# A change to a kernel

A Trainium2 kernel in raw Bass. Each change is traced through the code before it is run; then its result is given, and at the end why.

## The inputs

From the reference program:

~~~python
D_MODEL = 2048
BATCH = 1
SEQ = 256
DEPTH = 1
CHUNK = 64
N_META = 16
LEAD_PAD = CHUNK - N_META
Q_BLOCK = 128
MIX_WIDTH = D_MODEL
RET_WIDTH = MIX_WIDTH // 2
MLA_WIDTH = MIX_WIDTH - RET_WIDTH
RET_HEADS = 8
RET_HEAD_DIM = RET_WIDTH // RET_HEADS
MLA_HEADS = 8
MLA_V_DIM = MLA_WIDTH // MLA_HEADS
MLA_NOPE_DIM = 128
MLA_ROPE_DIM = 64
Q_LORA = 512
KV_LORA = 256
MLA_QK_DIM = MLA_NOPE_DIM + MLA_ROPE_DIM
D_FF = 4 * D_MODEL
ROPE_BASE = 10000.0
EPS = 1e-6
IN_SIZES = [RET_WIDTH, RET_WIDTH, RET_WIDTH, RET_WIDTH, Q_LORA, KV_LORA, MLA_ROPE_DIM]
IN_WIDTH = int(sum(IN_SIZES))
IN_SPLITS = [int(v) for v in np.cumsum(IN_SIZES)[:-1]]
kernel_name = "hymba_retention_mla_streaming_block"
_drawn_inputs = setup_inputs
def setup_inputs(seed: int = 0) -> dict:
    key = jax.random.key(seed)
    ks = jax.random.split(key, 16)
    f32 = jnp.float32
    def w(k, shape, fan_in):
        return jax.random.normal(k, shape, f32) * (fan_in ** -0.5)
    def gain(k, shape):
        return 1.0 + 0.02 * jax.random.normal(k, shape, f32)
    return {
        "x": jax.random.normal(ks[0], (BATCH, SEQ, D_MODEL), f32),
        "meta_tokens": jax.random.normal(ks[1], (N_META, D_MODEL), f32),
        "norm_mix_g": gain(ks[2], (DEPTH, D_MODEL)),
        "w_in": w(ks[3], (DEPTH, D_MODEL, IN_WIDTH), D_MODEL),
        "ret_out_g": gain(ks[4], (DEPTH, RET_WIDTH)),
        "q_norm_g": gain(ks[5], (DEPTH, Q_LORA)),
        "w_uq": w(ks[6], (DEPTH, Q_LORA, MLA_HEADS * MLA_QK_DIM), Q_LORA),
        "kv_norm_g": gain(ks[7], (DEPTH, KV_LORA)),
        "w_uk": w(ks[8], (DEPTH, KV_LORA, MLA_HEADS * MLA_NOPE_DIM), KV_LORA),
        "w_uv": w(ks[9], (DEPTH, KV_LORA, MLA_HEADS * MLA_V_DIM), KV_LORA),
        "mla_out_g": gain(ks[10], (DEPTH, MLA_WIDTH)),
        "w_o": w(ks[11], (DEPTH, MIX_WIDTH, D_MODEL), MIX_WIDTH),
        "norm_mlp_g": gain(ks[12], (DEPTH, D_MODEL)),
        "w_up": w(ks[13], (DEPTH, D_MODEL, D_FF), D_MODEL),
        "w_down": w(ks[14], (DEPTH, D_FF, D_MODEL), D_FF),
        "final_norm_g": gain(ks[15], (D_MODEL,)),
    }
def setup_inputs(seed=0):
    import zlib
    import numpy as np
    out = dict(_drawn_inputs(seed))
    spreads = {}
    factors = {'ret_out_g': 8.0,
     'q_norm_g': 4.841,
     'kv_norm_g': 3.386,
     'mla_out_g': 4.997,
     'norm_mlp_g': 3.66,
     'final_norm_g': 2.751}
    for name, (base, spread) in spreads.items():
        noise = np.random.default_rng([zlib.crc32(name.encode()), seed]).standard_normal(out[name].shape)
        drawn = base * np.exp(spread * noise) if base else spread * noise
        out[name] = __import__('jax').numpy.asarray(drawn.astype(out[name].dtype))
    for name, factor in factors.items():
        out[name] = (out[name] * factor).astype(out[name].dtype)
    return out
~~~

## The kernel

This version passes the check below. Parts that the changes do not touch are left out, as marked.

~~~python
from contextlib import ExitStack
import numpy as np
import concourse.bass as bass
from concourse import mybir
F32 = mybir.dt.float32
F32R = mybir.dt.float32r
ALU = mybir.AluOpType
ACT = mybir.ActivationFunctionType
AX = mybir.AxisListType
P = 128
D = 2048
FRAMES = 256
META = 16
TOK = META + FRAMES
CHUNK = 64
HEADS = 8
HD = 128
NOPE, ROPE = 128, 64
QL, KVL = 512, 256
DFF = 8192
EPS = 1e-6
KT = D // P
W = KT * P
RAWS = 4
PLAN = [("kv", 0), ("kv", 1), *(("cq", k) for k in range(QL // P)), ("kr", 0), ("V", 0)]
for h in range(HEADS):
    PLAN += [("M", h // 2)] * (h % 2 == 0) + [("gate", h - 1)] * (h > 0) + [("q", h), ("k", h), ("v", h)]
PLAN += [("gate", HEADS - 1)]
CHUNK_OF = {name: c for c, name in enumerate(PLAN)}
BLOCK_OF = {name: b for b, name in enumerate(n for n in PLAN if n[0] not in "VM")}
# ... lines 31 to 38 stand in the diff
GROUP = 512
GROUPS = D // GROUP
PER_CHUNK = W // GROUP
HALF_D = SEG // 2
C_SEG = SEG + 2 * HALF_D
# ... lines 44 to 54 left out
PAIR_CHUNKS = [C_MLP + s * C_SEG + SEG + d for s in range(SEGS) for d, (kind, _) in enumerate(down_mix(s)) if kind == "pair"]
PAIR_OF = {c: i for i, c in enumerate(PAIR_CHUNKS)}
# ... lines 57 to 62 stand in the diff
M_R, M_K = 2 * QL, 3 * QL
K_ID, K_CEN, K_ONE, K_DIST, K_MASK, K_LG, K_COSR, K_SINR, K_COSM, K_SINM, K_EPS, K_SEL, K_TAIL = (
    0, 128, 256, 384, 896, 1312, 1320, 1592, 1864, 2136, 2432, 2433, 2435)
K_END = 2437
G_MIX, G_Q, G_KV, G_RET, G_MLA, G_MLP, G_FIN = 0, 16, 20, 22, 30, 38, 54
G_END = 70
# ... lines 69 to 76 left out
mla_s_ps mla_s mla_max mla_exp mla_inv mla_p pt_ps pt_m pt_f mla_o_ps mla_o mla_sq mla_ss mla_ss_ps mla_sd
mla_rstd mla_a mla_hi mla_lo
# ... lines 79 to 85 stand in the diff
w_0a w_0b w_0c w_1a w_1c part_hi part_lo""".split()
def hymba_block(nc, w_in, w_o, w_up, w_down, x_all, x_frames, gains_in, consts_in, gfin_in, out):
    ctx = ExitStack()
    with ctx:
        sem = {n: ctx.enter_context(nc.semaphore(n)) for n in EVENTS}
# ... lines 91 to 95 left out
        def place(name, shape, dt=F32):
            t = nc.alloc_sbuf_tensor_at(name, [P] + shape, dt, offset=here[0])
            size = 4
            for n in shape:
                size *= n
            here[0] += (size + 31) // 32 * 32
            return t
        raw = [place(f"raw{i}", [W]) for i in range(RAWS)]
        hi = [place(f"hi{i}", [W], F32R) for i in range(2)]
        lo = [place(f"lo{i}", [W], F32R) for i in range(2)]
        xs_at = here[0]
        xs = place("xs", [KT, 2 * TOK], F32R)
        hid_at = here[0]
        hid = place("hid", [2 * HEADS, 2 * TOK], F32R)
# ... lines 110 to 118 left out
        gate = place("gate", [FRAMES])
# ... lines 120 to 123 left out
        res = place("res", [TILES, D])
        half_at = here[0]
        half_b = [place(f"half_b{i}", [FRAMES]) for i in range(2)]
        gains = place("gains", [G_END])
# ... lines 128 to 130 left out
        rstdx = place("rstdx", [TOK])
        sum_sq = place("sum_sq", [FRAMES])
# ... lines 133 to 138 stand in the diff
        ones_r = place("ones_r", [P], F32R)
        mu = place("mu", [3])
        assert here[0] <= nc.sbuf_usable_end
        here[0] = hid_at + 2 * KT * TOK * 4
        mla_o = place("mla_o", [HEADS, FRAMES])
# ... lines 144 to 149 left out
        probs = place("probs", [SCORES])
        assert here[0] <= rest_at
# ... lines 152 to 158 stand in the diff
        x_sq = place("x_sq", [KT, TOK])
        here[0] = hid_at + HEADS * 2 * TOK * 4
# ... lines 161 to 174 left out
        pt_m = place("pt_m", [P])
# ... lines 176 to 190 left out
        gfin = place("gfin", [D])
# ... lines 192 to 212 left out
        fin_sq = place("fin_sq", [GROUP])
        here[0] = rstdx_at
        fin_ss = place("fin_ss", [TILES, GROUPS])
        fin_pre = place("fin_pre", [TILES])
# ... lines 217 to 222 left out
        def bank(name):
# ... lines 224 to 230 stand in the diff
        center = consts[:, K_CEN:K_CEN + P]
        ones = consts[:, K_ONE:K_ONE + P]
# ... lines 233 to 238 left out
        eps = consts[:, K_EPS:K_EPS + 1]
# ... lines 240 to 245 left out
        def gain(col):
            return gains[:, bass.ds(col, 1)]
# ... lines 248 to 262 left out
        def _(sp):
            def load(src, c, more=0):
                if c >= RAWS:
                    before = c - (RAWS_MLP if c >= C_MLP + RAWS_MLP else RAWS)
                    sp.wait_ge(sem["lo_ready"], 2 * before + 2 + 2 * more)
                    if before in PAIR_OF:
                        sp.wait_ge(sem["t_4"], PAIR_OF[before] + 1)
                sp.dma_start(raw[raw_of(c)][:], src).then_inc(raw_landed[raw_of(c)], 16)
# ... lines 271 to 288 left out
            sp.dma_start(consts[:], consts_in).then_inc(sem["consts_landed"], 16)
            load(w_in[6], 6)
            load(w_in[7], 7)
# ... lines 292 to 305 stand in the diff
                    load(w_up[SEG * s + j], c0 + j)
                for d in range(2 * HALF_D):
                    load(w_down[2 * HALF_D * s + d], c0 + SEG + d)
                    if s == SEGS - 1 and d == HALF_D:
                        sp.wait_ge(sem["chunk_used"], 2 * (c0 + SEG))
                        sp.dma_start(gfin[:], gfin_in).then_inc(sem["gfin"], 16)
# ... lines 312 to 315 left out
            sp.dma_start(out[:, 1, 0:ACT_SCALED], res[:, 1, 0:ACT_SCALED]).then_inc(sem["stored"], 16)
            sp.wait_ge(sem["fin_dve"], 4)
            sp.dma_start(out[:, 1, ACT_SCALED:], res[:, 1, ACT_SCALED:]).then_inc(sem["stored"], 16)
            sp.wait_ge(sem["stored"], 48)
        @block.tensor
# ... lines 321 to 327 stand in the diff
                    if n % 8 == 0:
                        pe.wait_ge(sem["lo_ready"], 2 * c + n // 8 + 1 + 2 * more)
                    if n == 0 and first and b >= 2:
                        pe.wait_ge(sem["acc_read"], b - 1 + bmore)
                    if ready is not None:
                        ready(k)
                    wh = hi[c % 2][:, k * P:k * P + P]
                    wl = lo[c % 2][:, k * P:k * P + P]
                    end = last and n == KT - 1
                    if end:
                        mm(a[:, FRAMES:], wl, hi_of(k), False, False)
# ... lines 339 to 346 stand in the diff
                return xs[:, k, META:TOK]
            def inside(steps):
                return lambda k: steps[k]() if k in steps else None
# ... lines 350 to 356 left out
            def narrow(name, ready=None):
                c, b = CHUNK_OF[name], BLOCK_OF[name]
                for k in range(KT):
                    if k % 8 == 0:
                        pe.wait_ge(sem["lo_ready"], 2 * c + k // 8 + 1)
                    if k == 0:
                        pe.wait_ge(sem["acc_read"], b - 1)
                    if ready is not None:
                        ready(k)
                    m = narrow_step(c, k, b)
                    if k % 8 == 7:
                        m.then_inc(sem["chunk_used"], 1)
# ... lines 369 to 376 left out
                        m.then_inc(sem["chunk_used"], 1)
                for c in range(2):
                    pe.wait_ge(sem["lo_ready"], 2 * c + 2)
# ... lines 380 to 384 left out
                            m.then_inc(sem["chunk_used"], 1)
                    m.then_inc(sem["chunk_used"], 1)
# ... lines 387 to 395 left out
                pe.wait_ge(sem["lo_ready"], 2 * c + 1)
# ... lines 397 to 403 left out
                m.then_inc(sem["chunk_used"], 1)
                pe.wait_ge(sem["lo_ready"], 2 * c + 2)
# ... lines 406 to 419 left out
                pe.wait_ge(sem["lo_ready"], 2 * c + 2)
# ... lines 421 to 444 left out
                                m.then_inc(sem["chunk_used"], 1)
# ... lines 446 to 453 left out
                pe.wait_ge(sem["mla_o"], h)
# ... lines 455 to 474 left out
                pe.wait_ge(sem["pt_m"], 2 * h + 2)
# ... lines 476 to 480 left out
                   True).then_inc(sem["mla_o_ps"], 1)
# ... lines 482 to 485 left out
                pe.wait_ge(sem["acc_read"], BLOCK_OF["v", g] + 1)
                pe.wait_ge(sem["qn_lo"], p + 1)
                if g:
                    pe.wait_ge(sem["ret_sd"], g)
# ... lines 490 to 504 left out
                   True).then_inc(sem["ret_o_ps"], 1)
            def ret_var(g):
                pe.wait_ge(sem["ones_r"], 1)
                pe.wait_ge(sem["ret_sq_hi"], g + 1)
                pe.wait_ge(sem["ret_sq_lo"], g + 1)
                mm(ps_y[:, 0:FRAMES], ones_r[:], sq_lo[:], True, False)
                mm(ps_y[:, 0:FRAMES], ones_r[:], sq_hi[:], False, True).then_inc(sem["var_ps"], 1)
# ... lines 512 to 528 left out
                mm(ps_kn[:, 0:FRAMES], ones, sum_sq[:]).then_inc(sem["mla_ss_ps"], 1)
            for h in range(HEADS):
# ... lines 531 to 546 left out
                if early:
                    mla_values(h)
                else:
# ... lines 550 to 589 stand in the diff
                elif s == SEGS - 1 and n % 2 == 0:
# ... lines 591 to 593 left out
                else:
                    assert t == 0
# ... lines 596 to 607 stand in the diff
                def mixed_act(n):
# ... lines 609 to 611 left out
                pe.wait_ge(sem["lo_ready"], 2 * c + 1)
# ... lines 613 to 620 left out
                pe.wait_ge(sem["lo_ready"], 2 * c + 2)
# ... lines 622 to 625 left out
                    pe.wait_ge(sem["acc_read"], B_MLP + SEG * (s + 1))
# ... lines 627 to 629 left out
            def quad_chunk(s, c, q, banks, firsts, lasts):
                for j in range(PER_CHUNK):
                    if j % 2 == 0:
                        pe.wait_ge(sem["lo_ready"], 2 * c + j // 2 + 1)
# ... lines 634 to 636 left out
                    if j % 2 == 1:
                        m.then_inc(sem["chunk_used"], 1)
            for s in range(SEGS):
                c0, b0 = C_MLP + s * C_SEG, B_MLP + s * SEG
                def m_parts(k):
                    pe.wait_ge(sem["m_lo"], k + 1)
# ... lines 643 to 656 stand in the diff
                    kind, n = mixes[d]
# ... lines 658 to 678 left out
                            pe.wait_ge(sem["lo_ready"], 2 * c + j // 2 + 1)
# ... lines 680 to 683 left out
        def _(act):
            def copy(o, i):
                return act.activation(o, i, ACT.Copy)
            def split_hi(c, part, more=0):
                if c >= C_END:
                    return
                if part == 0:
                    act.wait_ge(raw_landed[raw_of(c)], 16 * landings(c) + 4 * more)
                act.wait_ge(sem["chunk_used"], 2 * (c - 2) + part + 1 + 2 * more)
                if c in PAIR_OF and part == 1:
                    act.wait_ge(sem["t_2"], PAIR_OF[c] + 1)
                copy(halves(hi, c, part), raw_half(c, part)).then_inc(sem["hi_ready"], 1)
                if c in PAIR_OF and part == 1:
                    act.wait_ge(sem["t_4"], PAIR_OF[c] + 1)
                    act.wait_ge(sem["t_used"], PAIR_OF[c])
                    copy(t_hi[:], t_raw[:]).then_inc(sem["t_hi"], 1)
            def b_copy(c, w, more=0):
                act.wait_ge(sem["chunk_used"], 2 * c + 2 + 2 * more)
                return copy(half_b[w % 2][:], acc_of[0][:, FRAMES:]).then_inc(sem["half_b"], 1)
            acc_of = [None]
            def wide_block(c, b, w, more=0, ahead=True):
                acc_of[0] = acc[b % 2]
                if ahead:
                    split_hi(c + 2, 0, more)
                b_copy(c, w, more)
                if ahead:
                    split_hi(c + 2, 1, more)
            act.dma_start(gains[:], gains_in).then_inc(sem["gains_landed"], 16)
            act.dma_start(x_in[:, 0:2, :], x_all[:, 0:2, :]).then_inc(x_part[0], 16)
            act.wait_ge(sem["meta_pad"], 1)
# ... lines 714 to 721 left out
                                   scale=gain(G_MIX + k)).then_inc(sem["x_hi"], 1)
# ... lines 723 to 746 left out
            act.wait_ge(sem["acc_read"], 2)
# ... lines 748 to 751 left out
                act.wait_ge(sem["acc_read"], BLOCK_OF["cq", k] + 1)
# ... lines 753 to 773 left out
                act.wait_ge(sem["chunk_used"], 2 * c + 2)
                copy(plain[:], a[:, 0:TOK])
                copy(swapped_[0:64, :], a[64:128, 0:TOK])
                copy(swapped_[64:128, :], a[0:64, 0:TOK]).then_inc(sem["acc_read"], 1)
# ... lines 778 to 804 left out
                act.wait_ge(sem["chunk_used"], 2 * c + 2)
# ... lines 806 to 812 left out
                act.wait_ge(sem["acc_read"], BLOCK_OF["q", h] + 1)
# ... lines 814 to 824 left out
            def mla_turned(h):
                act.wait_ge(sem["pt_ps"], h + 1)
                for n in range(2):
                    act.activation(pt_m[0:2 * META, n * CHUNK:(n + 1) * CHUNK], ps_v[0:2 * META, CHUNK:P], ACT.Identity,
                                   scale=consts[0:2 * META, K_TAIL + n:K_TAIL + n + 1]).then_inc(sem["pt_m"], 1)
            def mla_square(h):
                act.wait_ge(sem["mla_o"], h + 1)
                act.activation(t2[:], mla_o[:, h, :], ACT.Square).then_inc(sem["mla_sq"], 1)
            def ret_decay(g):
                if g:
                    act.wait_ge(sem["ret_s"], 2 * g)
# ... lines 836 to 841 stand in the diff
            def ret_root(g):
                act.wait_ge(sem["var_ps"], g + 1)
                act.activation(z[:], ps_y[:, 0:FRAMES], ACT.Sqrt, bias=eps, scale=1.0 / HD).then_inc(sem["ret_sd"], 1)
            def ret_round(g):
                act.wait_ge(sem["ret_a"], g + 1)
                copy(hid[:, g, META:TOK], cen[:]).then_inc(sem["ret_hi"], 1)
            def gate_exp(g):
                act.wait_ge(sem["gate_z"], g + 1)
                act.activation(gate[:], gate_z[:], ACT.Exp, scale=-1.0).then_inc(sem["gate_exp"], 1)
            for h in range(HEADS):
# ... lines 852 to 873 left out
                if early:
                    mla_square(h)
                    split_hi(CHUNK_OF["v", h] + 2, 0)
# ... lines 877 to 887 stand in the diff
            acc_of[0] = acc[BLOCK_OF[LAST] % 2]
            def mla_round(k):
# ... lines 890 to 922 stand in the diff
            def read_out(s, g, names):
                for name in names:
                    copy(kept_of(g, name), prod[name][:]).then_inc(sem["p_read"], 1)
            def square(g, t):
# ... lines 927 to 931 left out
                    act.wait_ge(sem["fin_ss"], TILES * g + t)
                act.activation(fin_sq[:], res[:, t, g * GROUP:(g + 1) * GROUP], ACT.Square,
                               accum_out=fin_ss[:, t, g:g + 1]).then_inc(sem["fin_ss"], 1)
            for s in range(SEGS):
                c0, b0, w0 = C_MLP + s * C_SEG, B_MLP + s * SEG, W_MLP + s * SEG
                for j in range(SEG):
                    n = SEG * s + j
                    pair = (j - PLAIN) // 2
                    acc_of[0] = acc[(b0 + j) % 2]
# ... lines 941 to 951 stand in the diff
                        act.activation(sq[:], r[:], ACT.Square).then_inc(sem["up_sq"], 1)
                        act.activation(act_p[:, slot, 0:FRAMES], r[:], ACT.Square).then_inc(sem["up_hi"], 1)
                    elif s == SEGS - 1:
                        if pair == 0:
                            act.wait_ge(sem["merged"], 2 * STEPS * s)
                        act.activation(t2[:], r[:], ACT.Square).then_inc(sem["up_sq"], 1)
                        act.activation(act_x[:, pair, 0:FRAMES], r[:], ACT.Square).then_inc(sem["up_hi"], 1)
# ... lines 959 to 966 stand in the diff
                    split_hi(c + 2, 0)
                    if d == 0:
                        sums_hi(PAIRS * s + PAIRS - 1)
                    if kind == "second" and n == QUADS - 1:
                        act.wait_ge(sem["chunk_used"], 2 * c + 2)
# ... lines 972 to 976 left out
                        act.wait_ge(sem["chunk_used"], 2 * c + 2)
# ... lines 978 to 992 left out
                act.wait_ge(sem["fin_ss"], TILES * (GROUPS - 1) + t + 1)
                act.wait_ge(sem["fin_pre"], 3)
# ... lines 995 to 1000 left out
        def _(dve):
            def tt(o, a, b, op):
                return dve.tensor_tensor(o, a, b, op)
            def split_lo(c, part, more=0):
                if c >= C_END:
                    return
                p = PAIR_OF.get(c)
                if p is not None:
                    u = raw[raw_of(c)][:].rearrange("p (j f) -> p j f", j=PER_CHUNK)
                    t_of = t_raw[:].rearrange("p (j f) -> p j f", j=3)
                if p is not None and part == 0:
                    dve.wait_ge(raw_landed[raw_of(c)], 16 * landings(c))
                    if p:
                        dve.wait_ge(sem["t_lo"], p)
                    tt(t_of[:, 0:2, :], u[:, 1:3, :], u[:, 2:4, :], ALU.subtract).then_inc(sem["t_31"], 1)
                    dve.wait_ge(sem["t_31"], p + 1)
                    tt(u[:, 2, :], u[:, 1, :], t_of[:, 1, :], ALU.subtract).then_inc(sem["t_2"], 1)
                if p is not None and part == 1:
                    dve.wait_ge(sem["t_2"], p + 1)
                    tt(t_of[:, 2, :], u[:, 0, :], u[:, 2, :], ALU.subtract).then_inc(sem["t_4"], 1)
                dve.wait_ge(sem["hi_ready"], 2 * c + part + 1 + 2 * more)
                tt(halves(lo, c, part), raw_half(c, part), halves(hi, c, part).bitcast(F32),
                   ALU.subtract).then_inc(sem["lo_ready"], 1)
                if p is not None and part == 1:
                    dve.wait_ge(sem["t_hi"], p + 1)
                    tt(t_lo[:], t_raw[:], t_hi[:].bitcast(F32), ALU.subtract).then_inc(sem["t_lo"], 1)
            def sum_ab(o, b, w, wmore=0):
                dve.wait_ge(sem["half_b"], w + 1 + wmore)
                return tt(o, acc[b % 2][:, 0:FRAMES], half_b[w % 2][:], ALU.add)
            def x_rest(k):
                dve.wait_ge(sem["x_hi"], k + 1)
# ... lines 1032 to 1045 left out
                dve.wait_ge(sem["chunk_used"], 2 * c + 2)
                dve.tensor_copy(ckv[:, c, :], acc[c % 2][:, 0:TOK]).then_inc(sem["acc_read"], 1)
# ... lines 1048 to 1124 left out
            dve.wait_ge(sem["acc_read"], BLOCK_OF["kr", 0] + 1)
# ... lines 1126 to 1153 left out
                    dve.wait_ge(sem["chunk_used"], 2 * CHUNK_OF["V", 0] + 2)
# ... lines 1155 to 1195 left out
                dve.wait_ge(sem["acc_read"], BLOCK_OF["k", h] + 1)
# ... lines 1197 to 1204 left out
                dve.wait_ge(sem["chunk_used"], 2 * c + 2)
                tt(rv[:], acc[b % 2][:, 0:TOK], rstdx[:], ALU.mult).then_inc(sem["acc_read"], 1)
# ... lines 1207 to 1233 left out
                dve.wait_ge(sem["mla_o_ps"], h + 1)
                dve.tensor_copy(mla_o[:, h, :], ps_qn[:, 0:FRAMES]).then_inc(sem["mla_o"], 1)
# ... lines 1236 to 1260 left out
            def ret_norm(g):
                dve.wait_ge(sem["gate_exp"], g + 1)
                dve.wait_ge(sem["ret_sd"], g + 1)
                dve.scalar_tensor_tensor(out=gate[:], in0=gate[:], scalar=1.0, in1=z[:], op0=ALU.add,
                                         op1=ALU.mult).then_inc(sem["gate_den"], 1)
                dve.wait_ge(sem["gate_den"], g + 1)
                dve.reciprocal(r[:], gate[:]).then_inc(sem["ret_inv"], 1)
                dve.wait_ge(sem["ret_inv"], g + 1)
                dve.wait_ge(sem["gate"], g + 1)
                dve.scalar_tensor_tensor(out=cen[:], in0=cen[:], scalar=gain(G_RET + g), in1=r[:], op0=ALU.mult,
                                         op1=ALU.mult).then_inc(sem["ret_a"], 1)
            def ret_rest(g):
                dve.wait_ge(sem["ret_hi"], g + 1)
                tt(hid[:, g, TOK + META:], cen[:], hid[:, g, META:TOK].bitcast(F32), ALU.subtract).then_inc(sem["ret_lo"], 1)
# ... lines 1275 to 1277 left out
                sum_ab(gate_z[:], BLOCK_OF["gate", g], HALF_OF["gate", g]).then_inc(sem["acc_read"], 1)
# ... lines 1279 to 1310 left out
            def mla_scale(k):
                tt(mla_o[:, k, :], mla_o[:, k, :], rstd[:], ALU.mult).then_inc(sem["mla_a"], 1)
            def mla_rest(k):
                dve.wait_ge(sem["mla_hi"], k + 1)
                dve.scalar_tensor_tensor(out=hid[:, HEADS + k, TOK + META:], in0=mla_o[:, k, :], scalar=gain(G_MLA + k),
                                         in1=hid[:, HEADS + k, META:TOK].bitcast(F32), op0=ALU.mult,
# ... lines 1317 to 1358 stand in the diff
                   act_w[:, n % PAIRS, 0, P:].bitcast(F32), ALU.subtract).then_inc(sem["s_lo"], 1)
            def mixed_acts(n):
                a0, a1, b0_, b1 = t2[:, 0:P], t2[:, P:], sq[:, 0:P], sq[:, P:]
                tt(sums[:, 0, :], a1, b1, ALU.add).then_inc(sem["s_sum"], 1)
                tt(sums[:, 2, :], a0, a1, ALU.subtract).then_inc(sem["s_sum"], 1)
# ... lines 1364 to 1399 left out
            def group_gain(g):
                dve.wait_ge(sem["gfin"], 16)
                dve.wait_ge(sem["fin_ss"], TILES * (g + 1))
                for t in range(TILES):
                    part = res[:, t, g * GROUP:(g + 1) * GROUP]
                    tt(part, part, gfin[:, g * GROUP:(g + 1) * GROUP], ALU.mult).then_inc(sem["fin_g"], 1)
            merges = 0
            for s in range(SEGS):
                c0, b0, w0 = C_MLP + s * C_SEG, B_MLP + s * SEG, W_MLP + s * SEG
                for j in range(SEG):
                    n = SEG * s + j
                    pair = (j - PLAIN) // 2
# ... lines 1412 to 1417 stand in the diff
                    if j > PLAIN and j % 2 == 0:
                        sums_lo(PAIRS * s + pair - 1)
                    dve.wait_ge(sem["acc_read"], b0 + j + 1)
# ... lines 1421 to 1435 left out
                    if s and j < PLAIN:
                        for _ in range((2, 2, 1, 2, 2, 1, 2, 2)[j]):
                            merge(merges)
# ... lines 1439 to 1445 stand in the diff
                    if d == 0:
                        sums_lo(PAIRS * s + PAIRS - 1)
                    split_lo(c + 2, 1)
                    if kind == "second" and n == QUADS - 1:
                        dve.wait_ge(sem["chunk_used"], 2 * c + 2)
# ... lines 1451 to 1458 left out
                            dve.wait_ge(sem["chunk_used"], 2 * c + 2)
# ... lines 1460 to 1465 left out
                dve.tensor_reduce(fin_pre[:, t:t + 1], fin_ss[:, t, 0:GROUPS - 1], AX.X, ALU.add).then_inc(sem["fin_pre"], 1)
            dve.wait_ge(sem["fin_pre"], 2)
            dve.tensor_scalar(fin_pre[:], fin_pre[:], 1.0 / D, EPS, ALU.mult, ALU.add).then_inc(sem["fin_pre"], 1)
# ... lines 1469 to 1482 left out
        def _(pool):
            def tt(o, a, b, op):
                return pool.tensor_tensor(o, a, b, op)
            pool.memset(sum_sq[:], 0.0).then_inc(sem["meta_pad"], 1)
            def q_cos(h):
                pool.wait_ge(sem["acc_read"], BLOCK_OF["q", h] + 1)
                tt(rq[:], zq[:], cos_r[:, META:], ALU.mult).then_inc(sem["rq_cos"], 1)
            def k_cos(h):
                pool.wait_ge(sem["acc_read"], BLOCK_OF["k", h] + 1)
# ... lines 1492 to 1504 left out
            for h in range(HEADS):
# ... lines 1506 to 1510 left out
                k_cos(h)
# ... lines 1512 to 1529 stand in the diff
    c[:, K_ID:K_ID + P] = np.eye(P)
    c[:, K_CEN:K_CEN + P] = np.eye(P) - 1.0 / P
# ... lines 1532 to 1563 left out
def blocks(w):
    k, n = w.shape
    return w.reshape(k // P, P, n // P, P).transpose(2, 1, 0, 3).reshape(n // P, P, k)
# ... lines 1567 to 1571 left out
def kernel(x, meta_tokens, norm_mix_g, w_in, ret_out_g, q_norm_g, w_uq, kv_norm_g, w_uk, w_uv, mla_out_g, w_o,
# ... lines 1573 to 1602 left out
    frames = rows(a(x)[0].T)
    tokens = np.concatenate([rows(a(meta_tokens).T), frames], 2)
# ... lines 1605 to 1613 stand in the diff
    aps = {n: nc.dram_tensor(n, v.shape, mybir.dt.from_np(v.dtype), kind="ExternalInput").ap() for n, v in ins.items()}
    aps["out"] = nc.dram_tensor("out", (P, TILES, D), F32, kind="ExternalOutput").ap()
# ... lines 1616 to 1618 left out
~~~

## The check

Each version is built for the chip and then run in the instruction-level simulator with its race detector on. The run must end, and the outputs must be finite and agree with the reference within bounds. A version can fail by a data race, a semaphore race, a deadlock, NaN or inf, wrong values, a read of memory that it has not written, or a refusal by the build. The simulator fills memory that was never written with NaN and refuses most reads of bytes that still belong to an earlier tile.

## Change 1, to the kernel above

~~~diff
--- before.py
+++ after.py
@@ -31,8 +31,8 @@
 HALF_OF = {name: w for w, name in enumerate(n for n in PLAN if n[0] in ("cq", "q", "gate"))}
 LAST = ("gate", HEADS - 1)
 C_GATE7 = CHUNK_OF[LAST]
-C_WO, B_WO, W_WO = len(PLAN), len(BLOCK_OF), len(HALF_OF)
-C_MLP, B_MLP, W_MLP = C_WO + KT, B_WO + KT, W_WO + KT
+C_WO = len(PLAN)
+C_MLP, B_MLP, W_MLP = C_WO + KT, len(BLOCK_OF), len(HALF_OF)
 SEGS = 4
 SEG = DFF // P // SEGS
 TILES = FRAMES // P
@@ -57,6 +57,8 @@
 READ_ORDER = ("p2", "p6", "p1", "p7", "p5", "p4", "p3")
 STEPS = 7
 WO_ORDER = [*range(HEADS - 1), *range(HEADS, 2 * HEADS), HEADS - 1]
+WO_ALL = KT // 2
+WO_PARTS = (KT - WO_ALL) // PER_CHUNK
 PIECES = ((0, 0, 2), (0, 2, 4), (1, 0, 4), (0, 4, 8), (1, 4, 8))
 X_PARTS = ((0, 2), (2, 4), (4, 8), (8, 12), (12, 16))
 ACT_SCALED = 1024
@@ -79,7 +81,7 @@
 rq_sw rq_cos rq_sin rq_ready rk_cos rk_sin rk_ready decay ret_s_ps ret_y_ps ret_s ret_v
 ret_o_ps cen ret_mu ones_r ret_sq ret_sq_hi ret_sq_lo var_ps ret_sd ret_inv ret_a ret_hi ret_lo
 gate_z gate_exp gate_den gate
-x_back wo_res ht_ps ht gfin m_hi m_lo h_sq h_ss h_ss_ps h_sd h_rstd
+x_back wo_ps h_sum ht_ps ht gfin m_hi m_lo h_sq h_ss h_ss_ps h_sd h_rstd
 up_r up_sq up_hi up_lo s_sum s_hi s_lo t_31 t_2 t_4 t_hi t_lo t_used p_read p8_read merged
 dn_ps dn_h fin_ss fin_g fin_pre fin_sd fin_rstd fin_act fin_dve stored
 gains_landed consts_landed table_in
@@ -133,6 +135,7 @@
         rstd = place("rstd", [FRAMES])
         sq_at = here[0]
         sq = place("sq", [FRAMES])
+        diag = sq
         z = place("z", [FRAMES])
         r = place("r", [FRAMES])
         t2 = place("t2", [FRAMES])
@@ -152,7 +155,6 @@
         here[0] = hid_at + (2 * KT * TOK + HEADS * FRAMES) * 4
         decay = place("decay", [D_END])
         ret_v = place("ret_v", [3 * P])
-        h_res = place("h_res", [KT, FRAMES])
         assert here[0] <= rest_at
         here[0] = hid_at
         x_in = place("x_in", [KT, TOK])
@@ -224,7 +226,7 @@
             return ctx.enter_context(nc.psum_tensor(name, [P, 512], F32))
         acc = [bank(f"acc{i}") for i in range(2)]
         ps_qn, ps_qr, ps_kn, ps_v, ps_x, ps_y = (bank(n) for n in ("ps_qn", "ps_qr", "ps_kn", "ps_v", "ps_x", "ps_y"))
-        turned = (ps_qn, ps_qr)
+        wo_acc = ((ps_qn, ps_kn), (ps_v, acc[(BLOCK_OF[LAST] + 1) % 2]), (ps_qr, acc[BLOCK_OF[LAST] % 2]), (ps_x, ps_y))
         prod = {"p1": ps_qr, "p2": ps_kn, "p3": ps_v, "p4": acc[1], "p5": ps_x, "p6": ps_qn, "p7": acc[0], "p8": ps_y}
         tail_acc = {2: (ps_kn, ps_qn), 3: (ps_qr, ps_x)}
         ident = consts[:, K_ID:K_ID + P]
@@ -292,14 +294,12 @@
             with sp.Fori(1, C_WO // 4 - 1) as i:
                 for j in range(4):
                     load(w_in[4 * i + 4 + j], 4 + j, 4 * i)
-            for j in range(4):
+            for j in range(KT):
                 load(w_o[j], C_WO + j)
-            sp.wait_ge(sem["mla_o_ps"], HEADS)
-            sp.wait_ge(sem["ret_o_ps"], HEADS)
-            sp.dma_start(h_res[:], x_frames).then_inc(sem["x_back"], 16)
-            with sp.Fori(1, KT // 4) as i:
-                for j in range(4):
-                    load(w_o[4 * i + j], C_WO + j, 4 * i)
+                if j == 3:
+                    for done in ("mla_o_ps", "ret_o_ps", "gate_exp", "gate"):
+                        sp.wait_ge(sem[done], HEADS)
+                    sp.dma_start(res[:], x_frames).then_inc(sem["x_back"], 16)
             for s in range(SEGS):
                 c0 = C_MLP + s * C_SEG
                 for j in range(SEG):
@@ -321,7 +321,7 @@
         def _(pe):
             def mm(o, l, m, start=True, stop=True):
                 return pe.matmul(o, l, m, start=start, stop=stop)
-            def wide(c, b, wide_of, hi_of, more=0, bmore=0, first=True, last=True, span=(0, KT), ready=None, late=False):
+            def wide(c, b, wide_of, hi_of, more=0, bmore=0, first=True, last=True, span=(0, KT), ready=None):
                 a = acc[b % 2]
                 for n in range(*span):
                     k = n
@@ -339,8 +339,8 @@
                     m = mm(a[:].rearrange("p (a t) -> p a t", a=2), wh, wide_of(k), first and n == 0, end)
                     if not end:
                         m = mm(a[:, FRAMES:], wl, hi_of(k), False, False)
-                    if n % 8 == 7 and not (late and n == 7):
-                        m.then_inc(sem["chunk_used"], 2 if late else 1)
+                    if n % 8 == 7:
+                        m.then_inc(sem["chunk_used"], 1)
             def x_wide(k):
                 return xs[:, k, :].rearrange("p (a t) -> p a t", a=2)[:, :, META:]
             def x_hi(k):
@@ -550,40 +550,70 @@
                     mla_turn(h)
                 if h:
                     ret_var(h - 1)
-                narrow(("v", h), ready=inside({10: mla_total}) if early else None)
+                narrow(("v", h), ready=inside({12: mla_total}) if early else None)
                 if not early:
                     mla_values(h)
             frames(LAST, ready=inside({
                 3: lambda: ret_scores(HEADS - 1), 13: lambda: ret_values(HEADS - 1)}))
-            def hid_wide(k):
-                return hid[:, k, :].rearrange("p (a t) -> p a t", a=2)[:, :, META:]
-            def hid_hi(k):
-                return hid[:, k, META:TOK]
-            def wo_block(j, **more):
-                wide(C_WO + j, B_WO + j, lambda k: hid_wide(WO_ORDER[k]), lambda k: hid_hi(WO_ORDER[k]), **more)
-            def mixed(k, j):
+            def product(o, x, w, first, last):
+                mm(o[:], x[0], w[0], first, False)
+                mm(o[:], x[0], w[1], False, False)
+                return mm(o[:], x[1], w[0], False, last)
+            def unit(c, j):
+                return hi[c % 2][:, j * GROUP:(j + 1) * GROUP], lo[c % 2][:, j * GROUP:(j + 1) * GROUP]
+            def wo_ready(k):
                 tile = WO_ORDER[k]
-                if tile == 3 and j == 1:
-                    ret_var(HEADS - 1)
                 if tile < HEADS:
                     pe.wait_ge(sem["ret_lo"], tile + 1)
                 else:
                     pe.wait_ge(sem["mla_lo"], tile - HEADS + 1)
-            for span in ((0, HEADS - 1), (HEADS - 1, KT - 1), (KT - 1, KT)):
-                for j in range(2):
-                    wo_block(j, span=span, ready=lambda k, j=j: mixed(k, j), late=j == 1)
-            def turn(j):
-                pe.wait_ge(sem["acc_read"], B_WO + j + 1)
-                if j % 4 == 0 and j:
-                    pe.wait_ge(sem["ht"], TILES * (j // 4))
-                for t in range(TILES):
-                    m = pe.transpose(turned[t][:, j % 4 * P:j % 4 * P + P], h_res[:, j, t * P:t * P + P], ident)
-                if j % 4 == 3:
+            def wo_act(k, t):
+                tile = WO_ORDER[k]
+                return (hid[:, tile, META + t * P:META + t * P + P], hid[:, tile, TOK + META + t * P:TOK + META + t * P + P])
+            def wo_turn(g):
+                pe.wait_ge(sem["ht"], TILES * (g + 1))
+                for j in range(PER_CHUNK):
+                    for t in range(TILES):
+                        m = pe.transpose(wo_acc[g][j // 2][:, j % 2 * FRAMES + t * P:j % 2 * FRAMES + t * P + P],
+                                         res[:, t, g * GROUP + j * P:g * GROUP + j * P + P], ident)
                     m.then_inc(sem["ht_ps"], 1)
-            turn(0)
-            for j in range(2, KT):
-                wo_block(j)
-                turn(j - 1)
+            pe.wait_ge(sem["mla_o"], HEADS)
+            pe.wait_ge(sem["mla_sd"], 1)
+            pe.wait_ge(sem["pt_m"], 2 * HEADS)
+            for k in range(WO_ALL):
+                c = C_WO + k
+                wo_ready(k)
+                for g in range(GROUPS):
+                    if g % 2 == 0:
+                        pe.wait_ge(sem["lo_ready"], 2 * c + g // 2 + 1)
+                    for t in range(TILES):
+                        if k == 0 and g == 1 and t == 0:
+                            ret_var(HEADS - 1)
+                            pe.wait_ge(sem["acc_read"], BLOCK_OF[LAST])
+                        if k == 0 and g == 2 and t == 0:
+                            pe.wait_ge(sem["acc_read"], BLOCK_OF[LAST] + 1)
+                        if k == 0 and g == 3 and t == 1:
+                            pe.wait_ge(sem["ret_sd"], HEADS)
+                        m = product(wo_acc[g][t], wo_act(k, t), unit(c, g), k == 0, False)
+                    if g % 2 == 1:
+                        m.then_inc(sem["chunk_used"], 1)
+            for g in range(GROUPS):
+                for n in range(WO_PARTS):
+                    c = C_WO + WO_ALL + WO_PARTS * g + n
+                    k0 = WO_ALL + PER_CHUNK * n
+                    pe.wait_ge(sem["lo_ready"], 2 * c + 2)
+                    for t in range(TILES):
+                        for j in range(PER_CHUNK):
+                            wo_ready(k0 + j)
+                            m = product(wo_acc[g][t], wo_act(k0 + j, t), unit(c, j), False,
+                                        n == WO_PARTS - 1 and j == PER_CHUNK - 1)
+                            if t == TILES - 1 and j == 1:
+                                m.then_inc(sem["chunk_used"], 1)
+                        if n == WO_PARTS - 1 and t == 0:
+                            m.then_inc(sem["wo_ps"], 1)
+                    m.then_inc(sem["chunk_used"], 1)
+                    if n == 0 and g:
+                        wo_turn(g - 1)
             def act_of(s, n, t):
                 if n < PLAIN:
                     tile = act_p[:, n, :]
@@ -596,12 +626,6 @@
                     i = (n - PLAIN) // 2
                     return act_w[:, i, 0, 0:P], act_w[:, i, 1, 0:P]
                 return tile[:, t * P:t * P + P], tile[:, FRAMES + t * P:FRAMES + t * P + P]
-            def product(o, x, w, first, last):
-                mm(o[:], x[0], w[0], first, False)
-                mm(o[:], x[0], w[1], False, False)
-                return mm(o[:], x[1], w[0], False, last)
-            def unit(c, j):
-                return hi[c % 2][:, j * GROUP:(j + 1) * GROUP], lo[c % 2][:, j * GROUP:(j + 1) * GROUP]
             def pair_chunk(s, g, i, c):
                 mix, first, last = 2 * s + g, i == 0, i == PAIRS - 1
                 p, a, b = PAIR_OF[c], PLAIN + 2 * i, PLAIN + 2 * i + 1
@@ -643,14 +667,17 @@
                 if s:
                     pe.wait_ge(sem["p_read"], STEPS * 2 * s - 1)
                 for j in range(SEG):
-                    wide(c0 + j, b0 + j, x_wide, x_hi, ready=m_parts if s == 0 and j == 0 else None)
                     if s == 0 and j == 0:
-                        turn(KT - 1)
-                        pe.wait_ge(sem["h_ss"], KT)
-                        mm(ps_x[:, 0:FRAMES], ones, sum_sq[:]).then_inc(sem["h_ss_ps"], 1)
+                        pe.wait_ge(sem["m_lo"], KT - PER_CHUNK)
+                        wide(c0, b0, x_wide, x_hi, last=False, span=(0, 6))
+                        wo_turn(GROUPS - 1)
+                        wide(c0, b0, x_wide, x_hi, first=False, span=(6, KT), ready=m_parts)
+                        pe.wait_ge(sem["h_ss"], TILES)
+                        mm(ps_qn[:, 0:FRAMES], ones, diag[:]).then_inc(sem["h_ss_ps"], 1)
+                    else:
+                        wide(c0 + j, b0 + j, x_wide, x_hi)
                 cd = c0 + SEG
                 if s == 0:
-                    pe.wait_ge(sem["ht"], TILES * KT // 4)
                     pe.wait_ge(sem["h_sd"], 1)
                 mixes = down_mix(s)
                 for d in range(2 * HALF_D if s < SEGS - 1 else HALF_D):
@@ -836,6 +863,8 @@
                 act.activation(decay[:], dist, ACT.Exp, scale=consts[:, K_LG + g:K_LG + g + 1]).then_inc(sem["decay"], 1)
             def ret_out(g):
                 act.wait_ge(sem["ret_o_ps"], g + 1)
+                if g:
+                    act.wait_ge(sem["ret_lo"], g)
                 copy(cen[:], ps_qr[:, 0:FRAMES]).then_inc(sem["cen"], 1)
                 act.activation(sq[:], ps_qr[:, 0:FRAMES], ACT.Square).then_inc(sem["ret_sq"], 1)
                 act.activation(sq_hi[:], ps_qr[:, 0:FRAMES], ACT.Square).then_inc(sem["ret_sq_hi"], 1)
@@ -877,11 +906,12 @@
                     act.wait_ge(sem["mla_ss_ps"], 1)
                     act.activation(rstd[:], ps_kn[:, 0:FRAMES], ACT.Sqrt, bias=eps,
                                    scale=1.0 / (HEADS * HD)).then_inc(sem["mla_sd"], 1)
+                    ret_round(h - 1)
                     split_hi(CHUNK_OF["v", h] + 2, 1)
                 else:
                     v_block(h)
-                if h:
-                    ret_round(h - 1)
+                    if h:
+                        ret_round(h - 1)
                 if not early:
                     mla_square(h)
             g = HEADS - 1
@@ -890,33 +920,40 @@
                 act.wait_ge(sem["mla_a"], k + 1)
                 act.activation(hid[:, HEADS + k, META:TOK], mla_o[:, k, :], ACT.Identity,
                                scale=gain(G_MLA + k)).then_inc(sem["mla_hi"], 1)
-            for k in range(3):
-                mla_round(k)
             split_hi(C_GATE7 + 2, 0)
-            mla_round(3)
-            mla_round(4)
             ret_out(g)
             b_copy(C_GATE7, HALF_OF[LAST])
-            for k in range(5, HEADS):
-                mla_round(k)
             split_hi(C_GATE7 + 2, 1)
+            ret_root(g)
             gate_exp(g)
-            ret_root(g)
-            ret_round(g)
-            def wo_block(j, j0, more=0):
-                wide_block(C_WO + j0, B_WO + j0, W_WO + j0, more)
-                act.wait_ge(sem["acc_read"], B_WO + j0 + 1 + more)
-                act.activation(sq[:], h_res[:, j, :], ACT.Square).then_inc(sem["h_sq"], 1)
-                act.activation(xs[:, j, META:TOK], h_res[:, j, :], ACT.Identity,
-                               scale=gain(G_MLP + j)).then_inc(sem["m_hi"], 1)
-            def turned_read(n):
-                act.wait_ge(sem["ht_ps"], n + 1)
+            def h_square(g):
                 for t in range(TILES):
-                    copy(res[:, t, n * GROUP:(n + 1) * GROUP], turned[t][:]).then_inc(sem["ht"], 1)
-            for j in range(KT):
-                wo_block(j, j)
-                if j % 4 == 0 and j:
-                    turned_read(j // 4 - 1)
+                    act.wait_ge(sem["ht"], TILES * g + t + 1)
+                    if g or t:
+                        act.wait_ge(sem["h_sq"], TILES * g + t)
+                    act.activation(fin_sq[:], res[:, t, g * GROUP:(g + 1) * GROUP], ACT.Square,
+                                   accum_out=fin_ss[:, t, g:g + 1]).then_inc(sem["h_sq"], 1)
+            def m_round(g):
+                for j in range(PER_CHUNK):
+                    n = PER_CHUNK * g + j
+                    act.wait_ge(sem["ht_ps"], n + 1)
+                    act.activation(xs[:, n, META:TOK], wo_acc[g][j // 2][:, j % 2 * FRAMES:(j % 2 + 1) * FRAMES],
+                                   ACT.Identity, scale=gain(G_MLP + n)).then_inc(sem["m_hi"], 1)
+            for k in range(KT):
+                split_hi(C_WO + k + 2, 0)
+                split_hi(C_WO + k + 2, 1)
+                if k == 1:
+                    ret_round(g)
+                if 1 <= k <= 4:
+                    for n in range(2):
+                        mla_round(2 * k - 2 + n)
+                n, part = divmod(k - WO_ALL, WO_PARTS)
+                if n >= 1 and part == 0:
+                    h_square(n - 1)
+                if n >= 1 and part == 1:
+                    m_round(n - 1)
+            m_round(GROUPS - 1)
+            h_square(GROUPS - 1)
             def sums_hi(n):
                 act.wait_ge(sem["s_sum"], 4 * n + 4)
                 copy(act_w[:, n % PAIRS, 0, P:], sums[:].rearrange("p n t -> p (n t)")).then_inc(sem["s_hi"], 1)
@@ -941,11 +978,13 @@
                     split_hi(c0 + j + 2, 0)
                     if j > PLAIN and j % 2 == 0:
                         sums_hi(PAIRS * s + pair - 1)
+                    if s == 0 and j == 0:
+                        act.wait_ge(sem["h_sq"], TILES * GROUPS)
                     b_copy(c0 + j, w0 + j)
                     split_hi(c0 + j + 2, 1)
                     if s == 0 and j == 0:
                         act.wait_ge(sem["h_ss_ps"], 1)
-                        act.activation(rstd[:], ps_x[:, 0:FRAMES], ACT.Sqrt, bias=eps, scale=1.0 / D).then_inc(sem["h_sd"], 1)
+                        act.activation(rstd[:], ps_qn[:, 0:FRAMES], ACT.Sqrt, bias=eps, scale=1.0 / D).then_inc(sem["h_sd"], 1)
                     act.wait_ge(sem["up_r"], n + 1)
                     if j < PLAIN or j % 2:
                         slot = j if j < PLAIN else PLAIN + pair
@@ -959,8 +998,6 @@
                     else:
                         act.activation(t2[:], r[:], ACT.Square).then_inc(sem["up_sq"], 1)
                         act.activation(act_w[:, pair, 0, 0:P], r[:, 0:P], ACT.Square).then_inc(sem["up_hi"], 1)
-                    if s == 0 and j == 0:
-                        turned_read(GROUPS - 1)
                 cd = c0 + SEG
                 for d, (kind, n) in enumerate(down_mix(s)):
                     c, g = cd + d, d // HALF_D
@@ -1317,42 +1354,57 @@
                                          op1=ALU.subtract).then_inc(sem["mla_lo"], 1)
             g = HEADS - 1
             c = CHUNK_OF["v", g]
-            split_lo(c + 2, 0)
             ret_norm(g - 1)
             dve.wait_ge(sem["mla_sd"], 1)
             dve.reciprocal(rstd[:], rstd[:]).then_inc(sem["mla_rstd"], 1)
             dve.wait_ge(sem["chunk_used"], 2 * c + 2)
             tt(rv[:], acc[BLOCK_OF["v", g] % 2][:, 0:TOK], rstdx[:], ALU.mult).then_inc(sem["acc_read"], 1)
-            dve.wait_ge(sem["mla_rstd"], 1)
-            for k in range(3):
-                mla_scale(k)
+            ret_rest(g - 1)
+            split_lo(c + 2, 0)
             ret_in(g)
             split_lo(c + 2, 1)
-            ret_rest(g - 1)
-            for k in range(3, HEADS):
-                mla_scale(k)
             split_lo(C_GATE7 + 2, 0)
             sum_ab(gate_z[:], BLOCK_OF[LAST], HALF_OF[LAST]).then_inc(sem["acc_read"], 1)
             ret_sq_rest(g)
-            for k in range(HEADS):
-                mla_rest(k)
             split_lo(C_GATE7 + 2, 1)
-            ret_norm(g)
-            ret_rest(g)
-            def residual(n, b, res_ready):
-                dve.wait_ge(res_ready[0], res_ready[1])
-                tt(h_res[:, n, :], acc[b % 2][:, 0:FRAMES], t2[:], ALU.add).then_inc(sem["acc_read"], 1)
-            def wo_block(j, j0, m=0):
-                split_lo(C_WO + j0 + 2, 0, m)
-                residual(j, B_WO + j0, (sem["wo_res"], j + 1))
-                split_lo(C_WO + j0 + 2, 1, m)
-                dve.wait_ge(sem["m_hi"], j + 1)
-                dve.scalar_tensor_tensor(out=xs[:, j, TOK + META:], in0=h_res[:, j, :], scalar=gain(G_MLP + j),
-                                         in1=xs[:, j, META:TOK].bitcast(F32), op0=ALU.mult,
-                                         op1=ALU.subtract).then_inc(sem["m_lo"], 1)
-            with dve.Fori(0, KT // 4) as i:
-                for j in range(4):
-                    wo_block(4 * i + j, j, 4 * i)
+            dve.wait_ge(sem["mla_rstd"], 1)
+            def h_add(g):
+                for t in range(TILES):
+                    if t == 0:
+                        dve.wait_ge(sem["wo_ps"], g + 1)
+                    else:
+                        dve.wait_ge(sem["chunk_used"], 2 * (C_WO + WO_ALL + WO_PARTS * (g + 1)))
+                    part = res[:, t, g * GROUP:(g + 1) * GROUP]
+                    tt(part, wo_acc[g][t][:], part, ALU.add).then_inc(sem["ht"], 1)
+            def m_rest(g):
+                for j in range(PER_CHUNK):
+                    n = PER_CHUNK * g + j
+                    dve.wait_ge(sem["m_hi"], n + 2 - j % 2)
+                    dve.scalar_tensor_tensor(out=xs[:, n, TOK + META:], scalar=gain(G_MLP + n),
+                                             in0=wo_acc[g][j // 2][:, j % 2 * FRAMES:(j % 2 + 1) * FRAMES],
+                                             in1=xs[:, n, META:TOK].bitcast(F32), op0=ALU.mult,
+                                             op1=ALU.subtract).then_inc(sem["m_lo"], 1)
+            for k in range(KT):
+                split_lo(C_WO + k + 2, 0)
+                if k == 0:
+                    for n in range(HEADS):
+                        mla_scale(n)
+                if k == 1:
+                    ret_norm(g)
+                split_lo(C_WO + k + 2, 1)
+                if k == 2:
+                    ret_rest(g)
+                if 2 <= k <= 5:
+                    for n in range(2):
+                        mla_rest(2 * k - 4 + n)
+                n, part = divmod(k - WO_ALL, WO_PARTS)
+                if n >= 1 and part == 1:
+                    m_rest(n - 1)
+                if n >= 0 and part == 1:
+                    if n == 0:
+                        dve.wait_ge(sem["x_back"], 16)
+                    h_add(n)
+            m_rest(GROUPS - 1)
             def sums_lo(n):
                 dve.wait_ge(sem["s_hi"], n + 1)
                 tt(act_w[:, n % PAIRS, 1, P:], sums[:].rearrange("p n t -> p (n t)"),
@@ -1412,6 +1464,12 @@
                     split_lo(c0 + j + 2, 0)
                     sum_ab(z[:], b0 + j, w0 + j).then_inc(sem["acc_read"], 1)
                     if s == 0 and j == 0:
+                        dve.wait_ge(sem["h_sq"], TILES * GROUPS)
+                        dve.tensor_reduce(fin_pre[:], fin_ss[:], AX.X, ALU.add).then_inc(sem["h_sum"], 1)
+                        dve.wait_ge(sem["h_sum"], 1)
+                        for t in range(TILES):
+                            dve.tensor_scalar(diag[:, t * P:t * P + P], ident, fin_pre[:, t:t + 1], None,
+                                              ALU.mult).then_inc(sem["h_ss"], 1)
                         dve.wait_ge(sem["h_sd"], 1)
                         dve.reciprocal(rstd[:], rstd[:]).then_inc(sem["h_rstd"], 1)
                         dve.wait_ge(sem["h_rstd"], 1)
@@ -1439,7 +1497,7 @@
                             merges += 1
                 cd = c0 + SEG
                 if s == 0:
-                    dve.wait_ge(sem["ht"], TILES * KT // 4)
+                    dve.wait_ge(sem["ht"], TILES * GROUPS)
                 for d, (kind, n) in enumerate(down_mix(s)):
                     c, g = cd + d, d // HALF_D
                     split_lo(c + 2, 0)
@@ -1512,18 +1570,6 @@
                 mla_sum(h)
             gate_norm(HEADS - 1)
             gate_mul(HEADS - 1)
-            def res_sum(n, w, wm, done):
-                pool.wait_ge(sem["half_b"], w + 1 + wm)
-                tt(t2[:], half_b[w % 2][:], h_res[:, n, :], ALU.add).then_inc(done, 1)
-            pool.wait_ge(sem["mla_ss_ps"], 1)
-            pool.memset(sum_sq[:], 0.0).then_inc(sem["meta_pad"], 1)
-            pool.wait_ge(sem["meta_pad"], 2)
-            pool.wait_ge(sem["x_back"], 16)
-            with pool.Fori(0, KT // 4) as i:
-                for j in range(4):
-                    res_sum(4 * i + j, W_WO + j, 4 * i, sem["wo_res"])
-                    pool.wait_ge(sem["h_sq"], 4 * i + j + 1)
-                    tt(sum_sq[:], sum_sq[:], sq[:], ALU.add).then_inc(sem["h_ss"], 1)
 def constants():
     f = np.float32
     c = np.zeros((P, K_END), f)
@@ -1605,9 +1651,11 @@
     g = [a(norm_mix_g)[0], a(q_norm_g)[0], a(kv_norm_g)[0], a(ret_out_g)[0], a(mla_out_g)[0], a(norm_mlp_g)[0],
          a(final_norm_g)]
     gains = np.concatenate([v.reshape(-1, P).T for v in g], 1)
-    out_proj = blocks(a(w_o)[0].reshape(KT, P, D)[WO_ORDER].reshape(D, D))
+    wo = a(w_o)[0].reshape(KT, P, GROUPS, GROUP)[WO_ORDER]
+    late = wo[WO_ALL:].reshape(WO_PARTS, PER_CHUNK, P, GROUPS, GROUP).transpose(3, 0, 2, 1, 4)
+    out_proj = np.concatenate([wo[:WO_ALL].reshape(WO_ALL, P, W), late.reshape(KT - WO_ALL, P, W)])
     ins = {"w_in": stream_in, "w_o": out_proj, "w_up": up, "w_down": down,
-           "x_all": tokens, "x_frames": frames, "gains_in": gains, "consts_in": constants(),
+           "x_all": tokens, "x_frames": a(x)[0].reshape(TILES, P, D).transpose(1, 0, 2), "gains_in": gains, "consts_in": constants(),
            "gfin_in": np.broadcast_to(a(final_norm_g)[None], (P, D))}
     ins = {n: np.ascontiguousarray(v) for n, v in ins.items()}
     nc = bacc.Bacc("TRN2", target_bir_lowering=False, num_devices=1)
~~~

### Trace

1. Hunks in order.
- Constants: `B_WO` and `W_WO` go, and `B_MLP = len(BLOCK_OF)`. `WO_ALL = 8`, `WO_PARTS = 2`.
- Events: `wo_ps` and `h_sum` replace `wo_res`.
- Memory: `diag = sq`, `h_res` goes, and `wo_acc` names all eight banks.
- SP: sixteen unrolled `w_o` loads, with `x_frames` into `res`.
- PE: `wide` loses `late`. `mla_total` moves to 12. The output projection becomes row products plus `wo_turn`, and the first MLP block is split at 6.
- ACT: `ret_out` gains a wait and `ret_round` moves. New `h_square` and `m_round`.
- DVE: reordered tail, new `h_add`, `m_rest` and diagonal.
- Pool: the residual block goes. Host: new `w_o` and `x_frames` layouts.

2. Bank parity. The plan without V and M has 7 + 32 = 39 blocks, so LAST is block 38. Then `wo_acc` is (qn,kn), (v,acc1), (qr,acc0), (x,y): eight distinct banks. `B_MLP` is 39, so the first MLP block uses acc1 and the second acc0.

3. Are the banks free at k=0? Group 0 follows `mla_o` 8 (ps_qn) and `mla_sd` 1 (ps_kn). Group 1 follows `pt_m` 16, and acc1 follows `acc_read` 38, the read of v7. `ret_var(7)` waits for `ret_sq_hi` 8, ACT's last read of ps_qr. acc0 follows `acc_read` 39, and ps_y follows `ret_sd` 8. Some users of ps_kn and ps_x stand in lines left out.

4. Can the handover hang? ACT's `ret_root(7)` needs `var_ps` 8. PE issues that at k=0, g=1, needing only chunk C_WO and DVE's `ret_sq_rest(7)`. DVE reaches it after `sum_ab`, fed by `b_copy`, which precedes `ret_root` on ACT. `ret_round(6)` waits for `ret_a` 7, which DVE's `ret_norm(6)` gives before its `mla_sd` wait. SP waits for `gate_exp` and `gate` only after chunk C_WO+3 is requested, and those need chunk C_WO alone. No cycle in the printed lines.

5. Operand order. k=0..6 takes tiles 0..6 and k=7 takes tile 8. DVE issues `mla_rest(0)` in its k=2, before the split for chunk C_WO+4. Chunk C_WO+8 takes tiles 9 to 12 and needs `mla_lo` 5, given in DVE's k=4. Tile 7 comes last and needs `ret_lo` 8, given in k=2. The host layout `transpose(3, 0, 2, 1, 4)` gives group, part, P, j, column, which matches `unit(c, j)` with `k0 = 8 + 4n`.

6. `chunk_used` counts. In the late chunks the first increment is at t=1, j=1, when both tiles have used units 0 and 1. The second is at the end. Two per chunk, 2*C_MLP after the last. `h_add` t=0 reads after `wo_ps`, while PE writes the other bank. t=1 waits for 2*(C_WO+8+2(g+1)), the full group. The split `wide` increments at n=7 and n=15 only, so two there also.

7. Residual and square sum. `h_add(0)` follows `x_back` 16. `ht` reaches 8. `h_square` writes `fin_ss` over the first columns of rstdx, which are last read by the v7 product. The placement of `fin_sq` is left out. The increment of ACT's `b_copy`, which DVE's z waits for, orders the earlier `h_square` writes before DVE's z. `tensor_reduce` takes [P,2,4] to [P,2], and ones times diag(ident * sum) broadcasts token sums: the right value. ps_qn was last read by `m_rest(0)`, covered by `m_lo` 12.

8. Does the removed pool block leave a wait behind? `wo_res`, `h_sq` and `h_ss` had users there. `h_ss` now reaches 2 and PE waits for `TILES` = 2. `sum_sq` is no longer read in the new statistic. Closed.

9. `wo_turn` counts. `m.then_inc(sem["ht_ps"], 1)` stands inside the j loop, outside t, so there is one increment per j. j=0 and j=1 go to columns 0..255 and 256..511 of one bank, and j=2 and j=3 to the other. ACT's `m_round` at j=0 waits only for `n + 1`, that is j=0's own transposes. Can ACT read a bank while PE writes its other half?

10. Group 0: `wo_turn(0)` is issued at g=1, n=0, after chunk C_WO+10. ACT reaches `m_round(0)` at k=11, after `split_hi(C_WO + 13, 1)`, which waits for `chunk_used` 2*(C_WO+11)+2. Chunk C_WO+11 is multiplied after all of `wo_turn(0)`, and PE matmuls complete in program order. So all four transposes pairs are finished. Group 1 (after chunk 12, `m_round` behind chunk 13) and group 2 (after chunk 14, behind chunk 15) close likewise.

11. Group 3: `wo_turn(GROUPS - 1)` is issued inside the first MLP block, after six steps of chunk c0. ACT's k=15 ends with `split_hi(C_WO + 17, 1)`, which waits for chunk C_WO+15 only, then `m_round(2)`. Next is `m_round(GROUPS - 1)`, with nothing that waits for c0. At n=12 it waits for `ht_ps` 13, which PE raises on the second transpose of j=0. PE then goes straight to j=1, writing ps_x columns 256..511, while ACT reads ps_x columns 0..255. No semaphore orders the two. ps_y repeats it with `ht_ps` 15 and j=3. The Trainium skill's PSUM page states that a TensorE write and a ScalarE read in the same bank and quadrant at once collide, at disjoint columns too.

12. Is ACT perhaps late enough? PE enters that block after `m_lo` 12, and `m_rest(2)` for n=11 needs `m_hi` 12, the end of `m_round(2)`. So ACT is already at the `ht_ps` 13 wait when the transposes come, and the first increment releases it beside j=1. DVE is guarded: `n + 2 - j % 2` makes it wait for both ACT reads of a bank. The ACT side has no such term.

13. Rest of the MLP start. acc1 is written after `m_lo` 12, so the turned values of groups 1 and 2 have been read. ps_x and ps_y are reused by the down products after `m_lo` 16. `m_rest(3)` precedes DVE's `sum_ab`, and PE's n=12..15 wait on it with no return edge, so no deadlock.

14. Weighing. Counts, layouts and the main handovers close. The one open place is group 3, where ACT's read of ps_x is unordered with PE's next transpose into the same bank, and likewise for ps_y. The data bytes are disjoint, so values need not suffer; the failure would be a reported bank conflict. The forecast is a data race of that kind, with some doubt over how finely bank access is judged and over the hidden aliases.

Verdict before the run: it fails with a data race (chance of passing: 40 in 100).

### Result

The version failed with a data race.

~~~text
PsumBankConflict: PSUM bank conflict (core 0): Activation READ(ps_x) and the earlier PE WRITE(ps_x) both use PSUM bank 6, partitions 0-31, and nothing orders them: the earlier instruction is PE instruction #2435 and engine Activation is only synchronized with PE instructions through #2433.
Prior Instruction I-3405 :  PE Matmult out=[dt.float32@ps_x_set+384:[[512, 128], [1, 128]]] in=[dt.float32@consts_72_set:[[2437, 128], [1, 128]], dt.float32@res_68_set+3712:[[4096, 128], [1, 128]]] start_tensor_calc=True stop_tensor_calc=True is_transpose=True tile_size=(128, 128) tile_position=(0, 0)  update:S[ht_ps]++1
Current Instruction I-8103 : ACT Activation wait:S[ht_ps]>=13 out=[dt.float32r@xs_57_set+6544:[[8704, 128], [1, 256]]] in=[dt.float32@ps_x_set:[[512, 128], [1, 256]], 0, dt.float32@gains_71_set+50:[[70, 128], [1, 1]], 0] func=ActivationFunctionType.Identity  update:S[m_hi]++1
~~~

## Trying a fix

Steps 9, 11 and 12 found this. The ACT read waiting for `ht_ps` 13 is `m_round(3)` at n=12, on ps_x (bank 6). The PE write at ps_x+384 is the second j=1 transpose, whose increment makes 14. The repair needs both column halves of a bank finished before ACT reads either.

~~~diff
--- before.py
+++ after.py
@@ -937,5 +937,5 @@
                 for j in range(PER_CHUNK):
                     n = PER_CHUNK * g + j
-                    act.wait_ge(sem["ht_ps"], n + 1)
+                    act.wait_ge(sem["ht_ps"], n + 2 - j % 2)
                     act.activation(xs[:, n, META:TOK], wo_acc[g][j // 2][:, j % 2 * FRAMES:(j % 2 + 1) * FRAMES],
                                    ACT.Identity, scale=gain(G_MLP + n)).then_inc(sem["m_hi"], 1)
~~~

The waits become 14, 14, 16, 16 for group 3, so ps_x is complete before its first read, and ps_y likewise; PE may fill ps_y while ACT reads ps_x, a different bank. The same line covers groups 0 to 2. PE issues all eight transposes of a group without waiting for `m_hi`, so no cycle arises, and `ht_ps` still ends at 16. The remaining risk is a later race through the aliases of `fin_sq` or other left-out lines, which the stopped run may have hidden. Chance of passing: 84 in 100.

The patched version passed the check.

The pass bears out that waiting for both column halves of a bank orders ACT behind PE for group 3, and the aliasing risk brought no error; the patched version was not run on a chip. The patch cures the fault. It gives up only the overlap of a read with the next transpose into the same bank, and keeps the change whole. Groups 0 to 2 were already ordered, so there the new count adds nothing. The try's sentence that the repair needs both column halves finished before ACT reads either is too strict: making PE wait for ACT's read of the first half before it writes the second would order the two as well.

## Why change 1 failed

The deciding rule is the one on the Trainium skill's PSUM page: a TensorE write and a ScalarE read in one bank and quadrant must not overlap, even at disjoint columns.

Before the change, `turn` raised `ht_ps` only at `j % 4 == 3`, after the last transpose into both banks, so a wait for `n + 1` in `turned_read` covered whole banks. The change raised it once per j and kept that form of count.

On a chip (not run), an actual overlap raises `PSUM_COLLISION`, and a colliding read mostly returns wrong data.

The trace in hindsight. Steps 11 and 12 decided it, and they hold.

Step 4 is false in "those need chunk C_WO alone": ACT's `split_hi(C_GATE7 + 2, 0)` and DVE's `split_lo(C_GATE7 + 2, 0)`, both for chunk C_WO+1, stand ahead of `gate_exp(g)` and `ret_sq_rest(g)`, so chunk C_WO+1 must have landed too. It is requested before C_WO+3, so the conclusion stands.

Step 5 is false in "before the split for chunk C_WO+4": both `split_lo` calls of k=2 stand ahead of `mla_rest(0)`, so it comes after that split and before the one for C_WO+5. Its conclusion stands.

Step 14 is false in "values need not suffer": the PSUM page says colliding reads mostly get wrong data, even at disjoint columns.

The result settles the doubt over how finely access is judged: by bank and partition group. Step 3 left some users of ps_kn and ps_x in left-out lines, and step 7 the placement of `fin_sq`; the pass shows that the checker found no fault there in the patched version.

To carry over. When a producer signals once per part and several parts share a PSUM bank and quadrant, check that each read by another engine is ordered against every write there: either the reader waits for the last part, or the producer waits for the read before it writes the next part. Check the last group separately, where a neighbouring wait that covered the earlier groups may be missing.
